# A change to a kernel

A Trainium2 kernel in Tile for eight cores. Each change is traced through the code before it is run; then its result is given, and at the end why.

## The inputs

From the reference program:

~~~python
D_MODEL = 1024
BATCH = 1
SEQ = 1024
DEPTH = 2
RET_HEADS = 4
RET_DK = 128
RET_DV = 256
RET_CHUNK = 128
RET_QK_W = RET_HEADS * RET_DK
RET_V_W = RET_HEADS * RET_DV
DN_HEADS = 8
DN_DK = 128
DN_DV = 128
DN_CHUNK = 64
DN_QK_W = DN_HEADS * DN_DK
DN_V_W = DN_HEADS * DN_DV
CONV_K = 4
CONV_W = 2 * DN_QK_W + DN_V_W
ROPE_BASE = 10000.0
EPS = 1e-6
SPLITS = (RET_QK_W, RET_QK_W, RET_V_W, RET_V_W,
          DN_QK_W, DN_QK_W, DN_V_W, DN_V_W, DN_HEADS, DN_HEADS,
          D_MODEL, D_MODEL)
IN_W = sum(SPLITS)
kernel_name = "hybrid_retention_gated_deltanet_parallel"
_drawn_inputs = setup_float32
def setup_float32(seed: int = 0) -> dict:
    key = jax.random.key(0)
    ks = jax.random.split(key, 12)
    f32 = jnp.float32
    x = jax.random.normal(ks[0], (BATCH, SEQ, D_MODEL), f32)
    norm_gain = 1.0 + 0.02 * jax.random.normal(ks[1], (DEPTH, D_MODEL), f32)
    w_in = jax.random.normal(ks[2], (DEPTH, D_MODEL, IN_W), f32) * D_MODEL ** -0.5
    conv_w = jax.random.normal(ks[3], (DEPTH, CONV_K, CONV_W), f32) * CONV_K ** -0.5
    a_log = jnp.log(jax.random.uniform(ks[4], (DEPTH, DN_HEADS), f32, 1.0, 16.0))
    dt = jnp.exp(jax.random.uniform(ks[5], (DEPTH, DN_HEADS), f32, np.log(1e-3), np.log(1e-1)))
    dt_bias = dt + jnp.log(-jnp.expm1(-dt))
    dn_norm_gain = 1.0 + 0.02 * jax.random.normal(ks[6], (DEPTH, DN_DV), f32)
    w_up_ret = jax.random.normal(ks[7], (DEPTH, RET_V_W, D_MODEL), f32) * RET_V_W ** -0.5
    w_up_dn = jax.random.normal(ks[8], (DEPTH, DN_V_W, D_MODEL), f32) * DN_V_W ** -0.5
    w_out = jax.random.normal(ks[9], (DEPTH, D_MODEL, D_MODEL), f32) * D_MODEL ** -0.5
    final_gain = 1.0 + 0.02 * jax.random.normal(ks[10], (D_MODEL,), f32)
    return {"x": x, "norm_gain": norm_gain, "w_in": w_in, "conv_w": conv_w, "a_log": a_log,
            "dt_bias": dt_bias, "dn_norm_gain": dn_norm_gain, "w_up_ret": w_up_ret,
            "w_up_dn": w_up_dn, "w_out": w_out, "final_gain": final_gain}
def setup_float32(seed=0):
    import zlib
    import numpy as np
    out = dict(_drawn_inputs(seed))
    spreads = {}
    factors = {'dn_norm_gain': 6.295, 'final_gain': 2.92}
    for name, (base, spread) in spreads.items():
        noise = np.random.default_rng([zlib.crc32(name.encode()), seed]).standard_normal(out[name].shape)
        drawn = base * np.exp(spread * noise) if base else spread * noise
        out[name] = __import__('jax').numpy.asarray(drawn.astype(out[name].dtype))
    for name, factor in factors.items():
        out[name] = (out[name] * factor).astype(out[name].dtype)
    return out
def setup_inputs():
    return {k: jnp.asarray(v).astype(jnp.bfloat16) for k, v in setup_float32(0).items()}
~~~

## The kernel

This version passes the check below. Parts that the changes do not touch are left out, as marked.

~~~python
import numpy as np
import ml_dtypes
import concourse.bass as bass
from concourse import mybir
from concourse.replica_groups import PhysicalAddress, get_dma_mask_from_physical, logical_to_physical_core_id
BF = mybir.dt.bfloat16
F32 = mybir.dt.float32
ACT = mybir.ActivationFunctionType
ALU = mybir.AluOpType
AX = mybir.AxisListType
NWB = 8
P = 128
NCH = 8
D = 1024
EPS = 1e-6
GROUP = [list(range(8))]
def input_shard_spec():
    return {"x": (None, ("core_a", "core_b", "hbm"), None)}
def _tables():
    bf = ml_dtypes.bfloat16
    half = 64
    inv = np.power(10000.0, -np.arange(half, dtype=np.float64) / half)
    pos = np.arange(1024, dtype=np.float64)
    ang = inv[:, None] * pos[None, :]
    cos = np.concatenate([np.cos(ang)] * 2, 0)
    sin = np.concatenate([np.sin(ang)] * 2, 0)
    rope = np.concatenate([cos, sin], 1).astype(bf)
    eye = np.eye(P)
    rot = np.zeros((P, P))
    for m in range(64):
        rot[m + 64, m] = -1.0
        rot[m, m + 64] = 1.0
    idx = np.arange(P)
    triu = (idx[:, None] <= idx[None, :]).astype(np.float64)
    maskneg = np.where(idx[:, None] <= idx[None, :], 0.0, -30000.0)
    lv = []
    for m in (1, 2, 4, 8, 16, 32, 64):
        bi, bj = idx[:, None] // m, idx[None, :] // m
        full = np.where((bi == bj + 1) & (bi % 2 == 1), -1.0, 0.0)
        lv.append(full.reshape(P, 64 // m, 2, m)[:, :, 0, :].reshape(P, 64))
    consts = np.concatenate([eye, rot, triu, maskneg, np.ones((P, 1))] + lv, 1).astype(bf)
    ret = []
    for c in range(8):
        h = c // 2
        lg = np.log1p(-np.power(2.0, -5.0 - h))
        mr = np.where(idx[:, None] <= idx[None, :], np.exp(-(idx[:, None] + 1.0) * lg), 0.0) * (P ** -0.5)
        kd = np.exp((P - 1 - idx) * lg) * (P ** -0.5)
        gd = np.full(P, np.exp(P * lg))
        eq = 4 * EPS * np.exp(-2 * (idx + 1.0) * lg)
        fl = [np.full(P, (c % 2) * np.exp(n * P * lg)) for n in range(4)]
        ret.append(np.concatenate([mr] + [v[:, None] for v in [kd, gd, eq] + fl], 1))
    return rope, consts, np.concatenate(ret, 0).astype(np.float32), triu.astype(np.float32)
def kernel(tc, ins, outs):
    nc = tc.nc
    V, S, G, T = nc.vector, nc.scalar, nc.gpsimd, nc.tensor
# ... lines 56 to 66 left out
    with ExitStack() as es:
        cp = es.enter_context(tc.sbuf_pool(name="const", bufs=1))
        wp = es.enter_context(tc.sbuf_pool(name="wts", bufs=1))
        ap = es.enter_context(tc.sbuf_pool(name="act", bufs=1))
        sp = es.enter_context(tc.sbuf_pool(name="small", bufs=2))
        pp = es.enter_context(tc.psum_pool(name="ps", bufs=1))
        def big():
            return pp.tile([P, 512], F32, tag="big", bufs=3, name="big")
        def inv():
            return pp.tile([P, 4, P], F32, tag="inv", bufs=3, name="inv")
        def misc(shape=None, dt=F32):
            return pp.tile(shape or [P, 512], dt, tag="misc", bufs=2, name="misc")
        xres = cp.tile([P, D], F32, name="xres")
        xb = ap.tile([P, D], BF, tag="sqq", name="xb")
        nc.sync.dma_start(out=xb[:], in_=ins["x"][0, :, :])
        cst = cp.tile([P, 4 * P + 1 + 7 * 64], BF, name="cst")
        nc.sync.dma_start(out=cst[:], in_=const_d[:, :])
        ident = cst[:, 0:P]
        rotm = cst[:, P:2 * P]
        triu = cst[:, 2 * P:3 * P]
        maskneg = cst[:, 3 * P:4 * P]
        ones = cst[:, 4 * P:4 * P + 1]
        lvl = [cst[:, 4 * P + 1 + i * 64:4 * P + 1 + (i + 1) * 64] for i in range(7)]
        neghalf = cp.tile([P, 8], F32, name="neghalf")
        V.memset(neghalf[:], -0.5)
        warm = cp.tile([P, 1], F32, name="warm")
        S.activation(out=warm[:], in_=neghalf[:, 0:1], func=ACT.Exp)
        def rsqrt(out, in_, n):
            return G.tensor_tensor(out=out, in0=in_, in1=neghalf[:, 0:n], op=ALU.pow)
        DEPS = {"after": None}
        def dma(out, in_):
            i = nc.sync.dma_start(out=out, in_=in_)
            if DEPS["after"] is not None:
                tc.add_manual_dep(i.ins, DEPS["after"].name,
                                  mybir.DependencyInfo(mybir.DependencyClass.Sync, mybir.DependencyReason.DATA),
                                  reason="queue behind the gather")
            return i
        def colslice(l, off, n, dyn):
            return w_in[l, :, bass.ds(dyn + off, n)].rearrange("(kt p) c -> p kt c", p=P)
        def bc(src_1d, n, name, tag):
            t = sp.tile([P, n], BF, tag=tag, bufs=1, name=name)
            dma(t[:], src_1d.partition_broadcast(P))
            return t
        gains = []
        W = []
        def load_weights(l):
            w = {}
            w["gn"] = bc(ins["norm_gain"][l, :], D, "gn", "gn")
            w["ba"] = wp.tile([P, 8, 2], BF, tag="wba", name="wba")
            nc.sync.dma_start(out=w["ba"][:, :, 0:1], in_=colslice(l, 7168, 1, pid))
            nc.sync.dma_start(out=w["ba"][:, :, 1:2], in_=colslice(l, 7176, 1, pid))
            w["dn"] = wp.tile([P, 8, 384], BF, tag="wdn", name="wdn")
            nc.sync.dma_start(out=w["dn"][:, :, 0:P], in_=colslice(l, 4096, P, pid * P))
            sc = sp.tile([P, 2], BF, tag="sc", name="sc")
# ... lines 121 to 123 left out
            cw = sp.tile([P, 3, 4], BF, tag="cw", name="cw")
# ... lines 125 to 128 left out
        def load_weights1(l, w):
            if l == 0:
                for i in range(2):
                    dma(rope_t[:, i * 512:(i + 1) * 512], rope_d[:, bass.ds((pid & 1) * 512 + i * D, 512)])
                dma(rt[:], ret_d[bass.ds(pid * P, P), :])
            w["rt"] = wp.tile([P, 8, 512], BF, tag="wrt", name="wrt")
            dma(w["rt"][:, :, P:2 * P], colslice(l, 512, P, (pid >> 1) * P))
            dma(w["rt"][:, :, 0:P], colslice(l, 0, P, (pid >> 1) * P))
            dma(w["rt"][:, :, 2 * P:4 * P], colslice(l, 1024, 256, (pid >> 1) * 256))
            for i, off in ((1, 3072), (2, 5120)):
                dma(w["dn"][:, :, i * P:(i + 1) * P], colslice(l, off, P, pid * P))
            w["dg"] = bc(ins["dn_norm_gain"][l, :], P, "dg", "dg")
        def wload(src, c, name):
            t = wp.tile([P, 8, 512], BF, tag="ww", bufs=NWB, name=name)
            dma(t[:], src[:, c * 512:(c + 1) * 512].rearrange("(kt p) c -> p kt c", p=P))
            return t
        def load_weights2(l, w, keys):
            srcs = {"rz": w_in[l, :, 2048:3072], "dz": w_in[l, :, 6144:7168],
                    "gr": w_in[l, :, 7184:8208], "gd": w_in[l, :, 8208:9232],
                    "ur": ins["w_up_ret"][l, :, :], "ud": ins["w_up_dn"][l, :, :],
                    "o": ins["w_out"][l, :, :]}
            for key in keys:
                w[key] = [wload(srcs[key], c, "w" + key) for c in range(2)]
        W.append(load_weights(0))
        rope_t = cp.tile([P, D], BF, name="rope")
        rt = cp.tile([P, P + 7], F32, name="rett")
        triuf = cp.tile([P, P], F32, name="triuf")
        onesf = cp.tile([P, P], F32, name="onesf")
        nc.sync.dma_start(out=triuf[:], in_=triu_d[:, :])
        PM = [[cp.tile([P, 4, P], BF, name=f"PM{m}_{q}") for q in range(2)] for m in range(6)]
        def norm_half(src, c, ss):
            junk = ap.tile([P, 512], BF, tag="ta", bufs=2, name="junk")
            sl = slice(c * 512, (c + 1) * 512)
            S.activation(out=junk[:], in_=src[:, sl], func=ACT.Square, scale=1.0 / 32, accum_out=ss[:, c:c + 1])
        xg = [None, None]
        def norm_gain_half(src, gn, c):
            xg[c] = ap.tile([P, 512], BF, tag="tb", bufs=2, name="xg")
            (G if src is xres and c else V).tensor_tensor(out=xg[c][:], in0=src[:, c * 512:(c + 1) * 512], in1=gn[:, c * 512:(c + 1) * 512], op=ALU.mult)
        def norm_fin(ss):
            m = sp.tile([P, 1], F32, tag="ms", name="ms")
            V.tensor_scalar(out=m[:], in0=ss[:, 0:1], scalar1=ss[:, 1:2], scalar2=EPS, op0=ALU.add, op1=ALU.add)
            r = sp.tile([P, 1], F32, tag="rs", name="rs")
            return r, rsqrt(r[:], m[:], 1)
        def transpose8(src, dst, eng):
            ps = misc([P, 8, P], BF)
            for i in range(8):
                T.transpose(ps[:, i, :], src(i), ident)
            if eng is S:
                S.copy(dst, ps[:])
            else:
                V.tensor_copy(dst, ps[:])
        for l in range(2):
            w = W[l]
            if l == 0:
                ss = sp.tile([P, 2], F32, tag="ss", name="ss")
# ... lines 184 to 189 left out
            dgr = ap.tile([P, P], BF, tag="dgr", name="dgr")
# ... lines 191 to 193 left out
            for c in range(2):
                ht = ap.tile([P, 4, P], BF, tag=f"hT{c}", name="hT")
                ps = misc([P, 4, P])
                for i in range(4):
                    tlast = T.matmul(ps[:, i, :], lhsT=xg[c][:, i * P:(i + 1) * P], rhs=dgr[:], start=True, stop=True)
                if l == 0 and c == 1:
                    with tc.issue_after(tlast.ins):
                        wps = big()
                        for i in range(11):
                            T.matmul(wps[:], lhsT=ident, rhs=cst[:, 0:512], start=True, stop=True)
                hcopy = (S.copy if c == 0 else V.tensor_copy)(ht[:], ps[:])
                if c == 0:
                    hcopy0 = hcopy
                hT.append(ht)
                ha = ap.tile([P, 8, 4, P], BF, tag=f"hA{c}", name="hA")
# ... lines 209 to 228 left out
            def hcol(n, kt):
                return hA[kt // 4][:, n, kt % 4, :]
            def hrow(hf, kt):
                return hA[kt // 4][:, 4 * hf:4 * hf + 4, kt % 4, :]
            def tokproj(wt):
                ps = big()
                for kt in range(8):
                    T.matmul(ps[:], lhsT=hT[kt // 4][:, kt % 4, :], rhs=wt[:, kt, :], start=(kt == 0), stop=(kt == 7))
                return ps
            zs = ap.tile([P, 2, D], BF, tag="zs", name="zs")
            tg = ap.tile([P, 2, D], BF, tag="tg", name="tg")
            tzlast = [None]
            def token_z():
                for i, key in enumerate(("rz", "dz")):
                    for c in range(2):
                        ps = tokproj(w[key][c])
                        tz = ap.tile([P, 512], BF, tag="th", bufs=2, name="tz")
                        tzlast[0] = S.activation(out=tz[:], in_=ps[:], func=ACT.Tanh, scale=0.5)
                        V.scalar_tensor_tensor(out=zs[:, i, c * 512:(c + 1) * 512], in0=tz[:], scalar=1.0, in1=ps[:],
                                               op0=ALU.add, op1=ALU.mult)
                G.tensor_tensor(out=zs[:, 1, :].rearrange("p (a b) -> p a b", a=8), in0=zs[:, 1, :].rearrange("p (a b) -> p a b", a=8),
                                in1=w["dg"][:].unsqueeze(1).to_broadcast([P, 8, P]), op=ALU.mult)
            def token_g(which):
                for i in which:
                    for c in range(2):
                        ps = tokproj(w[("gr", "gd")[i]][c])
                        S.activation(out=tg[:, i, c * 512:(c + 1) * 512], in_=ps[:], func=ACT.Tanh, scale=0.5)
            if l == 1:
                token_z()
            es2 = ExitStack()
            if l == 0:
                es2.enter_context(tc.issue_after(hcopy.ins))
                es2.enter_context(tc.issue_after(hcopy0.ins))
            dg = ap.tile([P, 3, 4, P], BF, tag="diag", name="diag")
            cwf = sp.tile([P, 3, 4], F32, tag="cwf", name="cwf")
            V.tensor_copy(cwf[:], w["cw"][:])
            for i in range(3):
                for t in range(4):
                    V.tensor_scalar(out=dg[:, i, t, :], in0=ident, scalar1=cwf[:, i, t:t + 1], scalar2=None, op0=ALU.mult)
            nega = sp.tile([P, 1], F32, tag="nega", name="nega")
            S.activation(out=nega[:], in_=w["sc"][:, 0:1], func=ACT.Exp)
            V.tensor_scalar(out=nega[:], in0=nega[:], scalar1=-1.0, scalar2=None, op0=ALU.mult)
            dtb = sp.tile([P, 1], F32, tag="dtb", name="dtb")
            V.tensor_copy(dtb[:], w["sc"][:, 1:2])
            with tc.issue_after(hcopy0.ins if l == 0 else tzlast[0].ins):
                S.preload_act_table_set("natural_log_exp_and_others")
            es2.close()
            pba = misc([P, 8, 2])
            kps = [big(), big()]
            for k4 in (range(4), range(4, 8)):
                for n in range(8):
                    for kt in k4:
                        T.matmul(pba[:, n, :], lhsT=hcol(n, kt), rhs=w["ba"][:, kt, :], start=(kt == 0 and n == 0),
                                 stop=(kt == 7), skip_group_check=True)
                for hf in range(2):
                    for kt in k4:
                        T.matmul(kps[hf][:], lhsT=w["dn"][:, kt, 0:P], rhs=hrow(hf, kt), start=(kt == 0), stop=(kt == 7))
            s2 = sp.tile([P, 2, 8], F32, tag="s2", name="s2")
            V.tensor_scalar(out=s2[:, 0, :], in0=pba[:, :, 0], scalar1=-1.0, scalar2=None, op0=ALU.mult)
            V.tensor_scalar(out=s2[:, 1, :], in0=pba[:, :, 1], scalar1=dtb[:, 0:1], scalar2=None, op0=ALU.add)
            ab = sp.tile([P, 2, 8], F32, tag="ab", name="ab")
            V.scalar_tensor_tensor(out=ab[:], in0=s2[:], scalar=-1.0, in1=s2[:], op0=ALU.mult, op1=ALU.max)
            S.activation(out=ab[:], in_=ab[:], func=ACT.Exp, scale=-1.0)
            lnop = S.activation(out=ab[:], in_=ab[:], func=ACT.Ln, bias=1.0)
            with tc.issue_after(lnop.ins):
                S.preload_act_table_set("exp_and_others")
            spl = sp.tile([P, 2, 8], F32, tag="spl", name="spl")
            V.scalar_tensor_tensor(out=spl[:], in0=s2[:], scalar=0.0, in1=ab[:], op0=ALU.max, op1=ALU.add)
            beta = sp.tile([P, 8], F32, tag="beta", name="beta")
            S.activation(out=beta[:], in_=spl[:, 0, :], func=ACT.Exp, scale=-1.0)
            g = sp.tile([P, 8], F32, tag="g", name="g")
            V.tensor_scalar(out=g[:], in0=spl[:, 1, :], scalar1=nega[:, 0:1], scalar2=None, op0=ALU.mult)
            gh = sp.tile([P, 2, 8], BF, tag="gh", name="gh")
            V.tensor_copy(gh[:, 0, :], g[:])
            V.tensor_tensor(out=gh[:, 1, :], in0=g[:], in1=gh[:, 0, :], op=ALU.subtract)
            pgc = misc([P, 2, 8])
            T.matmul(pgc[:, 0, :], lhsT=triuf[:], rhs=g[:], start=True, stop=True)
            T.matmul(pgc[:, 1, :], lhsT=onesf[:], rhs=g[:], start=True, stop=True)
            gcs = sp.tile([P, 2, 8], F32, tag="gcs", name="gcs")
            V.tensor_copy(gcs[:], pgc[:])
            e1 = sp.tile([P, 8], F32, tag="e1", name="e1")
            S.activation(out=e1[:], in_=gcs[:, 0, :], func=ACT.Exp)
            V.scalar_tensor_tensor(out=e1[:], in0=e1[:], scalar=-1.0, in1=beta[:], op0=ALU.mult, op1=ALU.mult)
            e2 = sp.tile([P, 8], F32, tag="e2", name="e2")
            V.tensor_tensor(out=e2[:], in0=gcs[:, 1, :], in1=gcs[:, 0, :], op=ALU.subtract)
            S.activation(out=e2[:], in_=e2[:], func=ACT.Exp)
            e3 = sp.tile([P, 8], F32, tag="e3", name="e3")
            S.activation(out=e3[:], in_=gcs[:, 1, :], func=ACT.Exp)
            hb = sp.tile([P, 8], F32, tag="hb", name="hb")
            V.tensor_scalar(out=hb[:], in0=beta[:], scalar1=0.5, scalar2=None, op0=ALU.mult)
            raw = ap.tile([P, 3, D + 4], BF, tag="raw", name="raw")
            V.memset(raw[:, :, 0:3], 0.0)
            k2 = ap.tile([P, 8, P], BF, tag="k2", name="k2")
            v2 = ap.tile([P, 8, P], BF, tag="v2", name="v2")
            qT = ap.tile([P, D], BF, tag="qT", name="qT")
            def dn_proj(i):
                for hf in range(2):
                    ps = big() if i else kps[hf]
                    for kt in range(8) if i else ():
                        T.matmul(ps[:], lhsT=w["dn"][:, kt, i * P:(i + 1) * P],
                                 rhs=hrow(hf, kt), start=(kt == 0), stop=(kt == 7))
                    if hf == 0:
                        S.copy(raw[:, i, 3:3 + 512], ps[:])
                    else:
                        V.tensor_copy(raw[:, i, 3 + 512:3 + 1024], ps[:])
            def dn_conv(i, hf):
                ps = big()
                if i == 1:
                    for t in range(4):
                        T.matmul(ps[:], lhsT=dg[:, i, t, :], rhs=raw[:, i, hf * 512 + t:hf * 512 + t + 512],
                                 start=(t == 0), stop=(t == 3))
                    dst = qT[:, hf * 512:(hf + 1) * 512]
                else:
                    for j in range(4):
                        n = 4 * hf + j
                        for t in range(4):
                            T.matmul(ps[:, j * P:(j + 1) * P], lhsT=raw[:, i, n * P + t:n * P + t + P],
                                     rhs=dg[:, i, t, :], start=(t == 0), stop=(t == 3))
                    dst = (k2 if i == 0 else v2)[:, 4 * hf:4 * hf + 4, :].rearrange("p a b -> p (a b)")
                th = ap.tile([P, 512], BF, tag="th", bufs=2, name="th")
                S.activation(out=th[:], in_=ps[:], func=ACT.Tanh, scale=0.5)
                V.scalar_tensor_tensor(out=dst, in0=th[:], scalar=1.0, in1=ps[:],
                                       op0=ALU.add, op1=ALU.mult)
            dn_proj(0)
            brk = sp.tile([P, 8], BF, tag="brk", name="brk")
            kT = ap.tile([P, 8, P], BF, tag="kT", name="kT")
            LT = ap.tile([P, 8, P], BF, tag="LT", name="LT")
            sq = ap.tile([P, 8, P], BF, tag="sqq", name="sq")
            kss = sp.tile([P, 8], F32, tag="kss", name="kss")
            rk = sp.tile([P, 8], F32, tag="rk", name="rk")
            for q in range(2):
                dn_conv(0, q)
                s4 = slice(4 * q, 4 * q + 4)
                for n in range(4 * q, 4 * q + 4):
                    S.activation(out=sq[:, n, :], in_=k2[:, n, :], func=ACT.Square, accum_out=kss[:, n:n + 1])
                V.tensor_scalar(out=kss[:, s4], in0=kss[:, s4], scalar1=4 * EPS, scalar2=None, op0=ALU.add)
                rkp = rsqrt(rk[:, s4], kss[:, s4], 4)
                ps = misc([P, 4, P], BF)
                for j in range(4):
                    T.transpose(ps[:, j, :], k2[:, 4 * q + j, :], ident)
                S.copy(kT[:, s4, :], ps[:])
                V.tensor_tensor(out=brk[:, s4], in0=beta[:, s4], in1=rk[:, s4], op=ALU.mult)
            EB = ap.tile([P, 8, P], BF, tag="EB", name="EB")
            DD = ap.tile([P, 8, P], BF, tag="DD", name="DD")
            ngc = sp.tile([P, 8], F32, tag="ngc", name="ngc")
            V.tensor_scalar(out=ngc[:], in0=gcs[:, 0, :], scalar1=-1.0, scalar2=None, op0=ALU.mult)
            for q in range(2):
                pd = inv()
                for j in range(4):
                    n = 4 * q + j
                    for hl in range(2):
                        T.matmul(pd[:, j, :], lhsT=gh[:, hl, n:n + 1].to_broadcast([P, P]), rhs=triu,
                                 start=(j == 0 and hl == 0), stop=(j == 3 and hl == 1), skip_group_check=True)
                S.activation(out=EB[:, 4 * q:4 * q + 4, :], in_=pd[:], func=ACT.Exp)
                T.matmul(pd[:], lhsT=ident, rhs=maskneg.unsqueeze(1).to_broadcast([P, 4, P]), start=False, stop=True,
                         skip_group_check=True)
                for j in range(4):
                    n = 4 * q + j
                    S.activation(out=DD[:, n, :], in_=pd[:, j, :], func=ACT.Exp, bias=ngc[:, n:n + 1])
            for q in range(2):
                ps = inv()
                for j in range(4):
                    n = 4 * q + j
                    T.matmul(ps[:, j, :], lhsT=kT[:, n, :], rhs=kT[:, n, :], start=True, stop=True)
                for j in range(4):
                    n = 4 * q + j
# ... lines 395 to 398 left out
            X = [ap.tile([P, 4, P], BF, tag=f"X{q}", name="X") for q in range(2)]
            Y = [ap.tile([P, 4, P], BF, tag=f"Y{q}", name="Y") for q in range(2)]
            with tc.issue_after(PMdone):
                for q in range(2):
                    G.tensor_copy(X[q][:], ident.unsqueeze(1).to_broadcast([P, 4, P]))
                    G.tensor_copy(Y[q][:], ident.unsqueeze(1).to_broadcast([P, 4, P]))
            def half(t, m, odd):
                return t[:].rearrange("p n (b two m) -> p n b two m", two=2, m=m)[:, :, :, odd, :]
            for lv in range(7):
                m = 1 << lv
                last = lv == 6
                Pm = []
                mkb = ap.tile([P, 8, 64], BF, tag="mkb", bufs=3, name="mkb")
                for q in (range(2) if lv == 0 else range(1)):
                    nn, s_ = (4, slice(4 * q, 4 * q + 4)) if lv == 0 else (8, slice(0, 8))
                    (V if lv == 0 else G).tensor_tensor(
                        out=mkb[:, s_, :], in0=lvl[lv].unsqueeze(1).to_broadcast([P, nn, 64]),
                        in1=brk[:, s_].unsqueeze(2).to_broadcast([P, nn, 64]), op=ALU.mult)
                for q in range(2):
                    mk = mkb[:, 4 * q:4 * q + 4, :]
                    ps = inv()[:].rearrange("p n c -> p (n c)")[:, 0:256].rearrange("p (n c) -> p n c", n=4)
                    for j in range(4):
                        T.matmul(ps[:, j, :], lhsT=LT[:, 4 * q + j, :], rhs=half(X[q], m, 0)[:, j, :, :], start=True, stop=True)
                    if last:
                        pm = ap.tile([P, 4, 64], BF, tag=f"PL{q}", name="PL")
                        V.tensor_tensor(out=pm[:], in0=ps, in1=mk, op=ALU.mult)
                        pe = pm[:]
                    else:
                        pm = PM[lv][q]
                        pe = half(pm, m, 0)
                        V.tensor_tensor(out=pe, in0=ps.rearrange("p n (b m) -> p n b m", m=m),
                                        in1=mk.rearrange("p n (b m) -> p n b m", m=m), op=ALU.mult)
                    Pm.append((pm, pe))
                for q in range(2):
                    pm, pe = Pm[q]
                    ps = inv()[:].rearrange("p n c -> p (n c)")[:, 0:256].rearrange("p (n c) -> p n c", n=4)
                    for j in range(4):
                        T.matmul(ps[:, j, :], lhsT=Y[q][:, j, :], rhs=pe[:, j], start=True, stop=False)
                        T.matmul(ps[:, j, :], lhsT=ident, rhs=half(X[q], m, 0)[:, j, :, :], start=False, stop=True)
                    S.copy(half(X[q], m, 0), ps.rearrange("p n (b m) -> p n b m", m=m))
                    if not last:
                        ps = inv()[:].rearrange("p n c -> p (n c)")[:, 0:256].rearrange("p (n c) -> p n c", n=4)
                        for j in range(4):
                            T.matmul(ps[:, j, :], lhsT=pm[:, j, :], rhs=half(Y[q], m, 1)[:, j, :, :], start=True, stop=True)
                        V.tensor_tensor(out=half(Y[q], m, 1), in0=half(Y[q], m, 1),
                                        in1=ps.rearrange("p n (b m) -> p n b m", m=m), op=ALU.add)
            rqk = ap.tile([P, 2, 512], BF, tag="sqq", name="rqk")
            qkT = ap.tile([P, 2, 512], BF, tag="qkT", name="qkT")
            for i in (1, 0):
                ps = big()
                for kt in range(8):
                    T.matmul(ps[:], lhsT=w["rt"][:, kt, i * P:(i + 1) * P],
                             rhs=hA[kt // 4][:, bass.ds(pt4, 4), kt % 4, :], start=(kt == 0), stop=(kt == 7))
                S.copy(rqk[:, i, :], ps[:])
            rv = ap.tile([P, 4, 256], BF, tag="rv", name="rv")
            for q in range(2):
                ps = big()
                for j in range(2):
                    for kt in range(8):
                        T.matmul(ps[:, j * 256:(j + 1) * 256],
                                 lhsT=hA[kt // 4][:, bass.ds(pt4 + (2 * q + j), 1), kt % 4, :].rearrange("p a b -> p (a b)"),
                                 rhs=w["rt"][:, kt, 2 * P:4 * P], start=(kt == 0), stop=(kt == 7))
                S.copy(rv[:, 2 * q:2 * q + 2, :].rearrange("p a b -> p (a b)"), ps[:])
            for i in (1, 0):
                ps2 = big()
                T.matmul(ps2[:], lhsT=rotm, rhs=rqk[:, i, :], start=True, stop=True)
                ta = ap.tile([P, 512], BF, tag="ta", bufs=2, name="ta")
                G.tensor_tensor(out=ta[:], in0=rqk[:, i, :], in1=rope_t[:, 0:512], op=ALU.mult)
                tb = ap.tile([P, 512], BF, tag="tb", bufs=2, name="tb")
                V.tensor_tensor(out=tb[:], in0=ps2[:], in1=rope_t[:, 512:1024], op=ALU.mult)
                V.tensor_tensor(out=qkT[:, i, :], in0=ta[:], in1=tb[:], op=ALU.add)
            rkd = ap.tile([P, 4, P], BF, tag="rkd", name="rkd")
            ps = pp.tile([P, 4, P], BF, tag="big", bufs=3, name="pk")
            for n in range(4):
                T.transpose(ps[:, n, :], qkT[:, 1, n * P:(n + 1) * P], ident)
            S.mul(rkd[:], ps[:], rt[:, P:P + 1])
            L = ap.tile([P, 4, 256], BF, tag="L", name="L")
            for q in range(2):
                pk = big()[:].rearrange("p (a b) -> p a b", a=2)
                for j in range(2):
                    n = 2 * q + j
                    T.matmul(pk[:, j, :], lhsT=rkd[:, n, :], rhs=rv[:, n, :], start=True, stop=True)
                for j in range(2):
                    n = 2 * q + j
                    if n == 0:
                        V.tensor_copy(L[:, 0, :], pk[:, 0, :])
                    else:
                        V.scalar_tensor_tensor(out=L[:, n, :], in0=L[:, n - 1, :], scalar=rt[:, P + 1:P + 2], in1=pk[:, j, :],
                                               op0=ALU.mult, op1=ALU.add)
            every = ap.tile([P, 8, 256], BF, tag="ors", name="every")
            with tc.collective(replica_groups=GROUP, shared_outs=[every[:]], sems=1, stream="st") as cc:
# ... lines 490 to 492 left out
            sc = ap.tile([P, 4, P], BF, tag="rsc", name="rsc")
            ps = big()
            for n in range(4):
                T.matmul(ps[:, n * P:(n + 1) * P], lhsT=qkT[:, 1, n * P:(n + 1) * P], rhs=qkT[:, 0, n * P:(n + 1) * P],
                         start=True, stop=True)
            V.tensor_tensor(out=sc[:], in0=ps[:].rearrange("p (a b) -> p a b", a=4),
                            in1=rt[:, 0:P].unsqueeze(1).to_broadcast([P, 4, P]), op=ALU.mult)
            dn_proj(1)
            for hf in range(2):
                dn_conv(1, hf)
            AK = ap.tile([P, 8, 2, P], BF, tag="AK", name="AK")
            for q in range(2):
                ps = inv()
                for j in range(4):
                    n = 4 * q + j
                    T.matmul(ps[:, j, :], lhsT=kT[:, n, :], rhs=qT[:, n * P:(n + 1) * P], start=True, stop=True)
                for j in range(4):
                    n = 4 * q + j
                    V.scalar_tensor_tensor(out=AK[:, n, 0, :], in0=ps[:, j, :], scalar=rk[:, n:n + 1], in1=DD[:, n, :],
                                           op0=ALU.mult, op1=ALU.mult)
            kbe = ap.tile([P, 8, P], BF, tag="kbe", name="kbe")
# ... lines 514 to 517 left out
            QA = ap.tile([P, 8, 2, P], BF, tag="QI", name="QA")
            V.tensor_tensor(out=QA[:, :, 0, :], in0=qT[:].rearrange("p (n t) -> p n t", n=8), in1=EB[:], op=ALU.mult)
            sqq = ap.tile([P, D], BF, tag="sqq", name="sqq")
            G.tensor_tensor(out=sqq[:], in0=qT[:], in1=qT[:], op=ALU.mult)
            dn_proj(2)
            for hf in range(2):
                dn_conv(2, hf)
            bv = v2
            for n in range(8):
# ... lines 527 to 530 left out
            R = ap.tile([P, 4, 256], BF, tag="R", name="R")
            Sin = every[:, bass.ds(pv6, 1), :].rearrange("p a b -> p (a b)")
            for n in range(4):
                if n == 0:
                    V.tensor_scalar(out=R[:, 0, :], in0=Sin, scalar1=rt[:, P + 3:P + 4], scalar2=None, op0=ALU.mult)
                else:
                    V.scalar_tensor_tensor(out=R[:, n, :], in0=Sin, scalar=rt[:, P + 3 + n:P + 4 + n], in1=L[:, n - 1, :],
                                           op0=ALU.mult, op1=ALU.add)
            ors = ap.tile([P, 8, 256], BF, tag="ors", name="ors")
            st6 = sp.tile([P, 4, 6], F32, tag="st6", name="st6")
            mv = sp.tile([P, 4, 2], F32, tag="mv", name="mv")
            rr = sp.tile([P, 4], F32, tag="rr", name="rr")
# ... lines 543 to 558 left out
            orr = ap.tile([P, 8, 256], BF, tag="orr", name="orr")
            with tc.collective(replica_groups=GROUP, shared_outs=[orr[:]], sems=1, stream="ar") as cc:
                (rs_,) = cc.sems
                inc = cc.remote_dma_broadcast_einops(orr[:], ors[:], remote_sem=rs_, rearrange="R P S F -> S P R F")
                cc.wait_inc(rs_, inc, acquire=[orr[:]])
            MN = ap.tile([P, 8, 2, P], BF, tag="MN", name="MN")
            for q in range(4):
# ... lines 566 to 581 left out
            cq = sp.tile([P, 8], F32, tag="cq", name="cq")
            V.tensor_scalar(out=cq[:], in0=pq[:], scalar1=4 * EPS, scalar2=4.0 * P * EPS, op0=ALU.add, op1=ALU.mult)
            ods = ap.tile([P, 8, P], BF, tag="k2", name="ods")
            oss = sp.tile([P, 8], F32, tag="oss", name="oss")
            ofs = sp.tile([P, 8], F32, tag="ofs", name="ofs")
            Sp = None
            def scan_step(n, Sp):
                Sn = None
                if n < 7:
                    pS = inv()[:, 0, :]
                    T.matmul(pS, lhsT=MN[:, n, 1, :], rhs=bv[:, n, :], start=True, stop=(n == 0))
                    if n:
                        T.matmul(pS, lhsT=QA[:, n, 1, :], rhs=Sp[:], start=False, stop=True)
                    Sn = ap.tile([P, P], BF, tag="Sst", bufs=2, name="Sst")
                    if n:
                        V.scalar_tensor_tensor(out=Sn[:], in0=Sp[:], scalar=e3[:, n:n + 1], in1=pS, op0=ALU.mult, op1=ALU.add)
                    else:
                        V.tensor_copy(Sn[:], pS)
                po = misc([P, P])
                T.matmul(po[:], lhsT=MN[:, n, 0, :], rhs=bv[:, n, :], start=True, stop=(n == 0))
                if n:
                    T.matmul(po[:], lhsT=QA[:, n, 0, :], rhs=Sp[:], start=False, stop=True)
                oj = ap.tile([P, P], BF, tag="oj", bufs=2, name="oj")
                S.activation(out=oj[:], in_=po[:], func=ACT.Square, accum_out=oss[:, n:n + 1])
                V.tensor_scalar(out=ofs[:, n:n + 1], in0=oss[:, n:n + 1], scalar1=4.0 / P, scalar2=cq[:, n:n + 1],
                                op0=ALU.mult, op1=ALU.add)
                rsqrt(ofs[:, n:n + 1], ofs[:, n:n + 1], 1)
                odl = S.mul(ods[:, n, :], po[:], ofs[:, n:n + 1])
                return Sn, odl
            og = [ap.tile([P, 8, P], BF, tag="kbe", name="ogr"), ap.tile([P, 8, P], BF, tag="kT", name="ogd")]
            def ret_gate():
                ogr_i = V.tensor_tensor(out=og[0][:].rearrange("p (h a) b -> p h (a b)", a=2),
                                in0=orr[:].rearrange("p (h s) f -> p h (s f)", s=2)[:, :, bass.ds(pv4, 256)],
                                in1=zs[:, 0, :].rearrange("p (h f) -> p h f", h=4), op=ALU.mult)
                return ogr_i
            for n in range(8 if l == 0 else 5):
                Sp, odlast = scan_step(n, Sp)
            with nullcontext() if l == 0 else tc.issue_after(ret_gate().ins):
                for n in range(5, 8 if l else 5):
                    Sp, odlast = scan_step(n, Sp)
                od = ap.tile([P, 8, P], BF, tag="qT", name="od")
                with tc.collective(replica_groups=GROUP, shared_outs=[od[:]], sems=1, stream="ad") as cc:
                    (rs_,) = cc.sems
                    inc = cc.remote_dma_broadcast_einops(od[:], ods[:], remote_sem=rs_, rearrange="R P S F -> S P R F")
                    cc.wait_inc(rs_, inc, acquire=[od[:]])
            if l == 0:
                token_z()
                ret_gate()
            token_g((0, 1))
            if l == 0:
                DEPS["after"] = ltlast.ins
                W.append(load_weights(1))
                DEPS["after"] = None
                load_weights1(1, W[1])
                load_weights2(0, W[0], ("ur",))
# ... lines 637 to 641 left out
            yr = ap.tile([P, D], BF, tag="EB", name="yr")
            yb = ap.tile([P, D], BF, tag="DD", name="yb")
            def up(i, key, hook):
                gT = []
                for c in range(2):
                    if i == 0:
                        ps = pp.tile([P, 4, P], BF, tag="big", bufs=3, name="pg")
                    else:
                        ps = misc([P, 4, P], BF)
                    for a in range(4):
                        T.transpose(ps[:, a, :], og[i][:, 4 * c + a, :], ident)
                    t = ap.tile([P, 4, P], BF, tag=f"X{c}", name="ogT")
                    (V.tensor_copy if c else S.copy)(t[:], ps[:])
                    gT.append(t)
                for c in range(2):
                    ps = big()
                    for kt in range(8):
                        T.matmul(ps[:], lhsT=gT[kt // 4][:, kt % 4, :], rhs=w[key][c][:, kt, :], start=(kt == 0), stop=(kt == 7))
# ... lines 660 to 663 left out
            def hook_r(c, ps):
                sl = slice(c * 512, (c + 1) * 512)
                with tc.issue_after(ogd_i.ins) if c else nullcontext():
                    V.scalar_tensor_tensor(out=yr[:, sl], in0=tg[:, 0, sl], scalar=1.0, in1=ps[:], op0=ALU.add, op1=ALU.mult)
            up(0, "ur", hook_r)
            yT = []
            def hook_d(c, ps):
                sl = slice(c * 512, (c + 1) * 512)
                V.scalar_tensor_tensor(out=yb[:, sl], in0=tg[:, 1, sl], scalar=1.0, in1=ps[:], op0=ALU.add, op1=ALU.mult)
                V.tensor_tensor(out=yb[:, sl], in0=yb[:, sl], in1=yr[:, sl], op=ALU.add)
                pt = misc([P, 4, P], BF)
                for a in range(4):
                    T.transpose(pt[:, a, :], yb[:, (4 * c + a) * P:(4 * c + a + 1) * P], ident)
                t = ap.tile([P, 4, P], BF, tag=f"PL{c}", name="yT")
                S.copy(t[:], pt[:])
                yT.append(t)
            up(1, "ud", hook_d)
            pso = [big(), big()]
            ss = sp.tile([P, 2], F32, tag="ss", name="ss")
# ... lines 683 to 700 left out
        for c in range(2):
            sl = slice(c * 512, (c + 1) * 512)
            hf_ = ap.tile([P, 512], BF, tag="tb", bufs=2, name="hf")
# ... lines 704 to 708 left out
            fA.append(ap.tile([P, 8, 512], BF, tag=f"hA{c}", name="fA"))
# ... lines 710 to 726 left out
~~~

## The check

Each version is built for the chip and then run in the instruction-level simulator with its race detector on. The run must end, and the outputs must be finite and agree with the reference within bounds. A version can fail by a data race, a semaphore race, a deadlock, NaN or inf, wrong values, a read of memory that it has not written, or a refusal by the build. The simulator fills memory that was never written with NaN and refuses most reads of bytes that still belong to an earlier tile. Tile gives a tile its slot at its first write; tiles of one tag take their slots in the order in which the code first writes them, while other ready work may be reordered; a deadlock over slots is found when the kernel is built.

## Change 1, to the kernel above

~~~diff
--- before.py
+++ after.py
@@ -23,13 +23,9 @@
     pos = np.arange(1024, dtype=np.float64)
     ang = inv[:, None] * pos[None, :]
     cos = np.concatenate([np.cos(ang)] * 2, 0)
-    sin = np.concatenate([np.sin(ang)] * 2, 0)
+    sin = np.concatenate([np.sin(ang), -np.sin(ang)], 0)
     rope = np.concatenate([cos, sin], 1).astype(bf)
     eye = np.eye(P)
-    rot = np.zeros((P, P))
-    for m in range(64):
-        rot[m + 64, m] = -1.0
-        rot[m, m + 64] = 1.0
     idx = np.arange(P)
     triu = (idx[:, None] <= idx[None, :]).astype(np.float64)
     maskneg = np.where(idx[:, None] <= idx[None, :], 0.0, -30000.0)
@@ -38,7 +34,7 @@
         bi, bj = idx[:, None] // m, idx[None, :] // m
         full = np.where((bi == bj + 1) & (bi % 2 == 1), -1.0, 0.0)
         lv.append(full.reshape(P, 64 // m, 2, m)[:, :, 0, :].reshape(P, 64))
-    consts = np.concatenate([eye, rot, triu, maskneg, np.ones((P, 1))] + lv, 1).astype(bf)
+    consts = np.concatenate([eye, triu, maskneg, np.ones((P, 1))] + lv, 1).astype(bf)
     ret = []
     for c in range(8):
         h = c // 2
@@ -79,14 +75,13 @@
         xres = cp.tile([P, D], F32, name="xres")
         xb = ap.tile([P, D], BF, tag="sqq", name="xb")
         nc.sync.dma_start(out=xb[:], in_=ins["x"][0, :, :])
-        cst = cp.tile([P, 4 * P + 1 + 7 * 64], BF, name="cst")
+        cst = cp.tile([P, 3 * P + 1 + 7 * 64], BF, name="cst")
         nc.sync.dma_start(out=cst[:], in_=const_d[:, :])
         ident = cst[:, 0:P]
-        rotm = cst[:, P:2 * P]
-        triu = cst[:, 2 * P:3 * P]
-        maskneg = cst[:, 3 * P:4 * P]
-        ones = cst[:, 4 * P:4 * P + 1]
-        lvl = [cst[:, 4 * P + 1 + i * 64:4 * P + 1 + (i + 1) * 64] for i in range(7)]
+        triu = cst[:, P:2 * P]
+        maskneg = cst[:, 2 * P:3 * P]
+        ones = cst[:, 3 * P:3 * P + 1]
+        lvl = [cst[:, 3 * P + 1 + i * 64:3 * P + 1 + (i + 1) * 64] for i in range(7)]
         neghalf = cp.tile([P, 8], F32, name="neghalf")
         V.memset(neghalf[:], -0.5)
         warm = cp.tile([P, 1], F32, name="warm")
@@ -236,7 +231,6 @@
                     T.matmul(ps[:], lhsT=hT[kt // 4][:, kt % 4, :], rhs=wt[:, kt, :], start=(kt == 0), stop=(kt == 7))
                 return ps
             zs = ap.tile([P, 2, D], BF, tag="zs", name="zs")
-            tg = ap.tile([P, 2, D], BF, tag="tg", name="tg")
             tzlast = [None]
             def token_z():
                 for i, key in enumerate(("rz", "dz")):
@@ -259,12 +253,12 @@
             if l == 0:
                 es2.enter_context(tc.issue_after(hcopy.ins))
                 es2.enter_context(tc.issue_after(hcopy0.ins))
-            dg = ap.tile([P, 3, 4, P], BF, tag="diag", name="diag")
+            dg = ap.tile([P, 2, 4, P], BF, tag="diag", name="diag")
             cwf = sp.tile([P, 3, 4], F32, tag="cwf", name="cwf")
             V.tensor_copy(cwf[:], w["cw"][:])
-            for i in range(3):
+            for i in (0, 2):
                 for t in range(4):
-                    V.tensor_scalar(out=dg[:, i, t, :], in0=ident, scalar1=cwf[:, i, t:t + 1], scalar2=None, op0=ALU.mult)
+                    V.tensor_scalar(out=dg[:, i // 2, t, :], in0=ident, scalar1=cwf[:, i, t:t + 1], scalar2=None, op0=ALU.mult)
             nega = sp.tile([P, 1], F32, tag="nega", name="nega")
             S.activation(out=nega[:], in_=w["sc"][:, 0:1], func=ACT.Exp)
             V.tensor_scalar(out=nega[:], in0=nega[:], scalar1=-1.0, scalar2=None, op0=ALU.mult)
@@ -332,22 +326,24 @@
                     else:
                         V.tensor_copy(raw[:, i, 3 + 512:3 + 1024], ps[:])
             def dn_conv(i, hf):
-                ps = big()
                 if i == 1:
-                    for t in range(4):
-                        T.matmul(ps[:], lhsT=dg[:, i, t, :], rhs=raw[:, i, hf * 512 + t:hf * 512 + t + 512],
-                                 start=(t == 0), stop=(t == 3))
+                    ps = qacc[:, hf * 512:(hf + 1) * 512]
+                    G.tensor_scalar(out=ps, in0=raw[:, 1, hf * 512:hf * 512 + 512], scalar1=cwf[:, 1, 0:1], scalar2=None, op0=ALU.mult)
+                    for t in range(1, 4):
+                        G.scalar_tensor_tensor(out=ps, in0=raw[:, 1, hf * 512 + t:hf * 512 + t + 512], scalar=cwf[:, 1, t:t + 1],
+                                               in1=ps, op0=ALU.mult, op1=ALU.add)
                     dst = qT[:, hf * 512:(hf + 1) * 512]
                 else:
+                    ps = big()[:]
                     for j in range(4):
                         n = 4 * hf + j
                         for t in range(4):
                             T.matmul(ps[:, j * P:(j + 1) * P], lhsT=raw[:, i, n * P + t:n * P + t + P],
-                                     rhs=dg[:, i, t, :], start=(t == 0), stop=(t == 3))
+                                     rhs=dg[:, i // 2, t, :], start=(t == 0), stop=(t == 3))
                     dst = (k2 if i == 0 else v2)[:, 4 * hf:4 * hf + 4, :].rearrange("p a b -> p (a b)")
                 th = ap.tile([P, 512], BF, tag="th", bufs=2, name="th")
-                S.activation(out=th[:], in_=ps[:], func=ACT.Tanh, scale=0.5)
-                V.scalar_tensor_tensor(out=dst, in0=th[:], scalar=1.0, in1=ps[:],
+                S.activation(out=th[:], in_=ps, func=ACT.Tanh, scale=0.5)
+                V.scalar_tensor_tensor(out=dst, in0=th[:], scalar=1.0, in1=ps,
                                        op0=ALU.add, op1=ALU.mult)
             dn_proj(0)
             brk = sp.tile([P, 8], BF, tag="brk", name="brk")
@@ -402,6 +398,10 @@
                 for q in range(2):
                     G.tensor_copy(X[q][:], ident.unsqueeze(1).to_broadcast([P, 4, P]))
                     G.tensor_copy(Y[q][:], ident.unsqueeze(1).to_broadcast([P, 4, P]))
+            XP = [misc([P, 4, P]) for q in range(2)]
+            for q in range(2):
+                T.matmul(XP[q][:], lhsT=ident, rhs=ident.unsqueeze(1).to_broadcast([P, 4, P]), start=True, stop=True,
+                         skip_group_check=True)
             def half(t, m, odd):
                 return t[:].rearrange("p n (b two m) -> p n b two m", two=2, m=m)[:, :, :, odd, :]
             for lv in range(7):
@@ -431,17 +431,18 @@
                     Pm.append((pm, pe))
                 for q in range(2):
                     pm, pe = Pm[q]
-                    ps = inv()[:].rearrange("p n c -> p (n c)")[:, 0:256].rearrange("p (n c) -> p n c", n=4)
                     for j in range(4):
-                        T.matmul(ps[:, j, :], lhsT=Y[q][:, j, :], rhs=pe[:, j], start=True, stop=False)
-                        T.matmul(ps[:, j, :], lhsT=ident, rhs=half(X[q], m, 0)[:, j, :, :], start=False, stop=True)
-                    S.copy(half(X[q], m, 0), ps.rearrange("p n (b m) -> p n b m", m=m))
+                        T.matmul(half(XP[q], m, 0)[:, j, :, :], lhsT=Y[q][:, j, :], rhs=pe[:, j], start=False, stop=True,
+                                 skip_group_check=True)
+                    S.copy(half(X[q], m, 0), half(XP[q], m, 0))
                     if not last:
                         ps = inv()[:].rearrange("p n c -> p (n c)")[:, 0:256].rearrange("p (n c) -> p n c", n=4)
                         for j in range(4):
                             T.matmul(ps[:, j, :], lhsT=pm[:, j, :], rhs=half(Y[q], m, 1)[:, j, :, :], start=True, stop=True)
                         V.tensor_tensor(out=half(Y[q], m, 1), in0=half(Y[q], m, 1),
                                         in1=ps.rearrange("p n (b m) -> p n b m", m=m), op=ALU.add)
+            qacc = ap.tile([P, D], F32, tag="tg", name="qacc")
+            dn_proj(1)
             rqk = ap.tile([P, 2, 512], BF, tag="sqq", name="rqk")
             qkT = ap.tile([P, 2, 512], BF, tag="qkT", name="qkT")
             for i in (1, 0):
@@ -460,12 +461,11 @@
                                  rhs=w["rt"][:, kt, 2 * P:4 * P], start=(kt == 0), stop=(kt == 7))
                 S.copy(rv[:, 2 * q:2 * q + 2, :].rearrange("p a b -> p (a b)"), ps[:])
             for i in (1, 0):
-                ps2 = big()
-                T.matmul(ps2[:], lhsT=rotm, rhs=rqk[:, i, :], start=True, stop=True)
                 ta = ap.tile([P, 512], BF, tag="ta", bufs=2, name="ta")
                 G.tensor_tensor(out=ta[:], in0=rqk[:, i, :], in1=rope_t[:, 0:512], op=ALU.mult)
                 tb = ap.tile([P, 512], BF, tag="tb", bufs=2, name="tb")
-                V.tensor_tensor(out=tb[:], in0=ps2[:], in1=rope_t[:, 512:1024], op=ALU.mult)
+                for a, b in ((0, 64), (64, 0)):
+                    V.tensor_tensor(out=tb[a:a + 64, :], in0=rqk[b:b + 64, i, :], in1=rope_t[b:b + 64, 512:1024], op=ALU.mult)
                 V.tensor_tensor(out=qkT[:, i, :], in0=ta[:], in1=tb[:], op=ALU.add)
             rkd = ap.tile([P, 4, P], BF, tag="rkd", name="rkd")
             ps = pp.tile([P, 4, P], BF, tag="big", bufs=3, name="pk")
@@ -497,7 +497,6 @@
                          start=True, stop=True)
             V.tensor_tensor(out=sc[:], in0=ps[:].rearrange("p (a b) -> p a b", a=4),
                             in1=rt[:, 0:P].unsqueeze(1).to_broadcast([P, 4, P]), op=ALU.mult)
-            dn_proj(1)
             for hf in range(2):
                 dn_conv(1, hf)
             AK = ap.tile([P, 8, 2, P], BF, tag="AK", name="AK")
@@ -627,6 +626,7 @@
             if l == 0:
                 token_z()
                 ret_gate()
+            tg = ap.tile([P, 2, D], BF, tag="tg", name="tg")
             token_g((0, 1))
             if l == 0:
                 DEPS["after"] = ltlast.ins
~~~

### Trace

1. The hunks, in order.
- `_tables`: the lower half of `sin` becomes negative; `rot` goes; the table narrows to 3·128+1+448 = 833 columns.
- `cst` and its slices: `triu`, `maskneg`, `ones`, `lvl` move down by 128; `rotm` goes.
- `tg` moves from before `token_z` to just before `token_g((0, 1))`.
- `dg`: [P,2,4,P], built for i in (0, 2), index `i // 2`.
- `dn_conv`: i == 1 runs on `G` into `qacc`; the other cases take `big()[:]`.
- `XP`: two `misc` banks seeded by identity matmuls.
- Level loop: the X update accumulates into `half(XP[q], m, 0)`; one `inv()` tile per q and level goes.
- `qacc`: F32 [P,D], tag "tg"; `dn_proj(1)` moves up before `rqk`.
- Rotary: two 64-partition `V.tensor_tensor` calls replace the `rotm` matmul and a `big()`.

2. Do the constant slices match the new table? Its order is eye 0:128, triu 128:256, maskneg 256:384, ones at 384, levels from 385. The last level is 385+6·64 = 769 to 833, the tile's width. The warm-up matmul reads `cst[:, 0:512]`, still inside 833, and its product is not consumed by printed code. The `const_d` declaration is left out; no verdict rests on it.

3. Is the rotation sign right? The old matmul gave out[m] = -x[m+64] for m < 64 and out[m+64] = x[m]. For (a,b) = (0,64), `tb[0:64]` = x[64:128] · rope_t[64:128, sin], where the table now holds -sin of the same 64 angles: -x·sin. For (64,0), `tb[64:128]` = x[0:64] · (+sin). Both agree. `rope_t[:, 512:1024]` is loaded with i = 1, offset D, so it is the sine half.

4. Are those partition starts legal? In the first call both inputs start at partition 64, in the second both at 0. The Trainium skill's VectorE page makes the hazardous and refused case two SBUF inputs starting in different quadrants; these pairs match. Only the output start differs, 0 against 64, and both are quadrant starts. The two calls together write all 128 partitions of `tb` before `V.tensor_tensor(out=qkT[:, i, :], ...)` reads it.

5. Can `qacc` and `tg` collide in their shared slot? `qacc` is 1024·4 = 4096 bytes per partition, `tg` 2·1024·2 = 4096, so the tag does not grow. In layer 0, `qacc` is written in `dn_conv(1, hf)` and last read by `V.scalar_tensor_tensor(out=dst, ... in1=ps` there. `tg` is first written by `token_g((0, 1))`, later. In layer 1, `qacc` waits for the hooks' reads of layer 0's `tg`, which come earlier in code. The sequence qacc, tg, qacc, tg has no tile needing its successor. The `token_g` closure finds `tg` bound before the call; `dn_conv` needs `qacc` only for i == 1, and it is bound before that.

6. Does the vector convolution match the matmul one? The old sum over t was cw[t] · raw[hf·512+t : +512]. Now t = 0 initialises `ps` and t = 1, 2, 3 add the same windows. For hf = 1 and t = 3 the window is columns 515 to 1026. The memset fills 0:3 and `dn_proj(1)` fills 3:515 and 515:1027, so column 1027 stays unwritten and unread. `cwf[:, 1, t:t+1]` is covered by `V.tensor_copy(cwf[:], w["cw"][:])`. The coefficient skips the bf16 rounding of `dg` only by being an fp32 copy of a bf16 value; the accumulator is F32.

7. Are those operands legal on `G`? `raw`, `cwf` and `qacc` are all SBUF, so the PSUM ban does not apply. In-place steps on one partition range stay with the same core, and Tile adds the waits. `G.scalar_tensor_tensor` is a new opcode on this engine: printed code runs `scalar_tensor_tensor` on `V` only. The Trainium skill does not say whether GpSimd takes that form, so it remains a build risk.

8. Is the reduced `dg` indexed right? i = 0 writes and reads slot 0, i = 2 writes and reads slot 1; i = 1 no longer reads `dg`. Coefficients still come from `cwf[:, i]`.

9. Can holding two `misc` banks block anything? The tag has bufs=2. Before `XP`, the printed users are `pba`, `pgc` and the two k2 transposes, all read by earlier code. Inside the seven levels only `inv()` is used. The printed next user is `po` in `scan_step`, after the last `S.copy` from `XP`. Lines 395 to 398 are left out. The printed instructions feeding the levels need no later `misc` tile, so no slot cycle forms. PSUM stays 3+3+2 = 8 banks.

10. Does accumulation survive seven levels? The seed is one matmul with start=True over [P,4,P], 512 columns, one full bank of 2 KiB and all four quadrants. The PSUM page of the Trainium skill says such a write clears and then sets the bits, and later matmuls without the flag add where set. No other start=True touches either bank while it is held. ScalarE reads leave bits alone.

11. Run the levels. lv 0, m = 1: each j targets 64 even columns, adding Yᵀ·pe to the identity; `S.copy` writes those columns of X in bf16. lv 3, m = 8: even blocks of 8, again old value plus product. lv 6, m = 64: output [P,1,64], rhs `pm[:]` sliced to [P,64], 64 elements each. The old code likewise paired [P,64] outputs with [P,b,m] operands, so element counts match. Columns outside the even half were unchanged before and are unchanged in both X and `XP`. `XP` is therefore X without repeated bf16 rounding.

12. Could the matmul and the copy meet in one bank? For one q, the level's four matmuls precede `S.copy` from the bank, and the next level's matmuls write it after. Tile orders accesses by different engines to the same bank. `XP[0]` and `XP[1]` are separate tiles, hence separate banks. The next level's ps reads X[q] after the copy, through the tracked tile.

13. Does moving `dn_proj(1)` up starve `big`? It takes two banks, each drained by one copy, then `rqk` continues. The `dn` columns 128:256 are loaded in `load_weights1`; `raw` slot 1 had no reader before. `big()[:]` in `dn_conv` is freed after its `V` read. The removed `ps2` takes its wait with it, and `tb` depends on `rqk` directly.

14. The riskiest values are the persistent sums in `XP`, closed by the full-bank `start=True` seed. The riskiest instruction is `G.scalar_tensor_tensor`, whose legality no printed line settles. No race, slot cycle or wrong index was found, so the forecast is that the version passes, with a build refusal as the leading alternative.

Verdict before the run: it passes the check (chance of passing: 73 in 100).

### Result

The version was refused by the build.

~~~text
ValueError: I-894: Engine Pool is invalid for TensorScalarPtr instruction. Must be DVE. A scalar_tensor_tensor runs only on the Vector engine (DVE), and the compiler refuses the program. Use nc.vector.scalar_tensor_tensor
~~~

## Trying a fix

Step 7 left this open: Pool is the engine behind G, and TensorScalarPtr is what G.scalar_tensor_tensor in dn_conv's i == 1 branch becomes. Only DVE takes it. Its call moves to V, where the same form already runs; G.tensor_scalar, which the message does not name, and qacc stay as written.

~~~diff
--- before.py
+++ after.py
@@ -331,5 +331,5 @@
                     G.tensor_scalar(out=ps, in0=raw[:, 1, hf * 512:hf * 512 + 512], scalar1=cwf[:, 1, 0:1], scalar2=None, op0=ALU.mult)
                     for t in range(1, 4):
-                        G.scalar_tensor_tensor(out=ps, in0=raw[:, 1, hf * 512 + t:hf * 512 + t + 512], scalar=cwf[:, 1, t:t + 1],
+                        V.scalar_tensor_tensor(out=ps, in0=raw[:, 1, hf * 512 + t:hf * 512 + t + 512], scalar=cwf[:, 1, t:t + 1],
                                                in1=ps, op0=ALU.mult, op1=ALU.add)
                     dst = qT[:, hf * 512:(hf + 1) * 512]
~~~

The only printed scalar_tensor_tensor on G goes to V, three calls per half. Its SBUF inputs and scalar all start at partition 0, and Tile makes V wait for the initial product from G. No tile or byte is added. What the refusal may have hidden is a limit on G.tensor_scalar with a per-partition scalar, or trouble with the long-held XP banks; both look less likely than a pass. Chance of passing: 80 in 100.

The patched version passed the check.

The run confirms that the engine of that one call was the fault, and that `G.tensor_scalar` with a per-partition scalar builds and `XP` gives right values; the patched version was not run on a chip. The patch cures the fault and adds no order beyond data dependences. It gives up part of the change: three of the four taps of each half leave `G` for `V`, while the convolution stays off TensorE.

## Why change 1 failed

The rule that decides is that an instruction form is accepted on some engines only; here it comes from the build's message, and operand memory or order cannot relax it. Before the change the taps of `i == 1` were summed by `T.matmul` with `start=(t == 0)`, and the fused step after it was issued on `V`.

On a chip. The build refuses this version, so no program exists and nothing reaches a chip.

The trace in hindsight. Step 7 reached the right line and left it open: it noted that "printed code runs `scalar_tensor_tensor` on `V` only" and called the call a build risk. Step 14 then put a pass ahead of a refusal, although nothing had established that the form exists on that engine. The printed code leaned the other way: `G` carries `tensor_tensor` and `tensor_copy`, while every fused form with a scalar and a second tensor stands on `V`, even where operands are SBUF only, as for `ab`, `spl`, `e1` and `R`. That pattern is a hint; the rule itself had to be known.

Step 6's sentence that the coefficient "skips the bf16 rounding" is muddled: `cwf` copies bf16 values, so `dg` holds the same coefficients exactly. Step 9's list of the printed `misc` users before `XP` omits the two `ps = misc([P, 4, P])` tiles of the `ht` loop, which `hcopy` reads before `XP`, so its conclusion is not affected. The trace named no second fault, and the patched version showed none.

To carry over. When a change moves an operation to another engine, check that this exact instruction form is accepted there, apart from operand memory and ordering. A `scalar_tensor_tensor` is accepted on the Vector engine only.
